# A change to a kernel

A Trainium2 kernel in raw Bass. Each change is traced through the code before it is run; then its result is given, and at the end why.

## The inputs

From the reference program:

~~~python
D_MODEL = 2048
BATCH = 1
SEQ = 256
DEPTH = 1
HEAD_DIM = 128
HA = 8
HA_KV = 2
H_IDX = 16
D_IDX = 64
TOPK_MAX = 256
HB = 8
ROPE_THETA = 500000.0
ROT_A = HEAD_DIM // 4
ROT_IDX = D_IDX // 4
Q_BLOCK = 128
D_FF = -(-8 * D_MODEL // (3 * 256)) * 256
D_PLE = 256
EPS = 1e-6
NEG_INF = float('-inf')
SPLIT_SIZES = (
    HA * HEAD_DIM,
    HA_KV * HEAD_DIM,
    HA_KV * HEAD_DIM,
    H_IDX * D_IDX,
    D_IDX,
    H_IDX,
    HB * HEAD_DIM,
    HB * HEAD_DIM,
    HB * HEAD_DIM,
    HB,
    D_MODEL,
    D_MODEL,
)
N_IN = sum(SPLIT_SIZES)
kernel_name = 'hybrid_dsa_fox_gated_block'
_drawn_inputs = setup_inputs
def setup_inputs(seed: int = 0) -> dict:
    key = jax.random.key(seed)
    ks = jax.random.split(key, 17)
    f32 = jnp.float32
    def normal(k, shape, fan_in):
        return jax.random.normal(k, shape, f32) * fan_in ** -0.5
    def gain(k, shape):
        return 1.0 + 0.05 * jax.random.normal(k, shape, f32)
    wa = HA * HEAD_DIM
    wb = HB * HEAD_DIM
    return {
        'x': jax.random.normal(ks[0], (BATCH, SEQ, D_MODEL), f32),
        'p': jax.random.normal(ks[1], (DEPTH, BATCH, SEQ, D_PLE), f32),
        'positions': jnp.broadcast_to(jnp.arange(SEQ, dtype=jnp.int32), (BATCH, SEQ)),
        'g_mix': gain(ks[2], (DEPTH, D_MODEL)),
        'w_in': normal(ks[3], (DEPTH, D_MODEL, N_IN), D_MODEL),
        'b_f': 1.0 + 0.5 * jax.random.normal(ks[4], (DEPTH, HB), f32),
        'w_o_a': normal(ks[5], (DEPTH, wa, D_MODEL), wa),
        'w_o_b': normal(ks[6], (DEPTH, wb, D_MODEL), wb),
        'w_out': normal(ks[7], (DEPTH, D_MODEL, D_MODEL), D_MODEL),
        'g_ffn': gain(ks[8], (DEPTH, D_MODEL)),
        'w_ffn_gate': normal(ks[9], (DEPTH, D_MODEL, D_FF), D_MODEL),
        'w_ffn_up': normal(ks[10], (DEPTH, D_MODEL, D_FF), D_MODEL),
        'w_ffn_down': normal(ks[11], (DEPTH, D_FF, D_MODEL), D_FF),
        'g_ple': gain(ks[12], (DEPTH, D_MODEL)),
        'w_ple_gate': normal(ks[13], (DEPTH, D_MODEL, D_MODEL), D_MODEL),
        'w_ple_proj': normal(ks[14], (DEPTH, D_PLE, D_MODEL), D_PLE),
        'g_final': gain(ks[15], (D_MODEL,)),
    }
def setup_inputs(seed=0):
    import zlib
    import numpy as np
    out = dict(_drawn_inputs(seed))
    spreads = {}
    factors = {'g_ple': 7.262}
    for name, (base, spread) in spreads.items():
        noise = np.random.default_rng([zlib.crc32(name.encode()), seed]).standard_normal(out[name].shape)
        drawn = base * np.exp(spread * noise) if base else spread * noise
        out[name] = jnp.asarray(drawn.astype(out[name].dtype))
    for name, factor in factors.items():
        out[name] = (out[name] * factor).astype(out[name].dtype)
    return out
~~~

## The kernel

This version passes the check below. Parts that the changes do not touch are left out, as marked.

~~~python
import concourse.bass as bass
from concourse import mybir
F32 = mybir.dt.float32
F32R = mybir.dt.float32r
I32 = mybir.dt.int32
ALU = mybir.AluOpType
ACT = mybir.ActivationFunctionType
AX_X = mybir.AxisListType.X
ds = bass.ds
P = 128
D_MODEL, TOK, D_FF, D_PLE = 2048, 256, 5632, 256
HA, HA_KV, H_IDX, D_IDX, HB, HEAD = 8, 2, 16, 64, 8, 128
# ... lines 13 to 22 left out
WIDE = 512
KW = 2
CHUNK = KC * GROUP
# ... lines 26 to 61 left out
PLE_CH = K_CH + 1
W_SLOTS, H_SLOTS = 12, 6
HALVES = (5, N_FFN - 5)
HALF = HALVES[0]
LAST_UNITS = (HALF - 1, N_FFN - 1)
GROUPS = 3
# ... lines 68 to 77 stand in the diff
I_DOWN_1 = I_REST + MIXED * HALVES[1]
I_PLE = I_DOWN_1 + 2 * STRIPS[1]
I_END = I_PLE + PLE_CH * N_WIDE
def unit_at(u):
    if u == 0:
        return 0
# ... lines 84 to 88 left out
def groups_of_strips(half):
    return [strips_at(half, m) + at for m in range(2) for at in DOWN_AT[half]]
# ... lines 91 to 118 left out
class Count:
# ... lines 120 to 125 left out
    def enter(self, i, steps, first=0):
        self.fixed -= first * steps
        self.start, self.steps, self.moving = self.fixed, steps, i * steps
    def leave(self, end):
        assert self.fixed - self.start == self.steps, self.fixed - self.start
        self.fixed, self.moving = self.start + end * self.steps, 0
def hybrid_layer(nc, c_rows, x, p, positions, g_mix, w_in, b_f, w_o_a, w_o_b, w_out, g_ffn, w_ffn_gate,
# ... lines 133 to 142 left out
    def sb(name, kb, shape, dt=F32):
        return nc.alloc_sbuf_tensor_at(name, [P, *shape], dt, offset=base + int(kb * 1024))
    x_tok = sb("x_tok", 0, [2, D_MODEL])
    heads_o = sb("heads_o", 16, [KT, 2 * TOK], F32R)
    xg = sb("xg", 16, [2, KT, TOK], F32R)
    junk = sb("junk", 16, [2, D_MODEL])
    hn = sb("hn", 48, [KT, 2 * TOK], F32R)
    mixed = sb("mixed", 48, [2, KT, TOK], F32R)
    ff = sb("ff", 48, [2, 4 * HALVES[1], TOK], F32R)
    x_sum = sb("x_sum", 84, [GROUPS, 2, 2, P])
# ... lines 153 to 158 stand in the diff
    h_ring = sb("h_ring", 112, [H_SLOTS, CHUNK], F32R)
    w_ring = sb("w_ring", 136, [W_SLOTS, CHUNK])
    l_ring = sb("l_ring", 136, [W_SLOTS, CHUNK], F32R)
    gates = sb("gates", 80, [2, 2, D_MODEL])
    q_idx = sb("q_idx", 80, [KT_O, TOK])
    rope = sb("rope", 104, [4, 2 * TOK])
# ... lines 165 to 229 left out
    acc = nc.alloc_psum_tensor("acc", [P, 4, 512], F32)
    side = nc.alloc_psum_tensor("side", [P, 4, 512], F32)
# ... lines 232 to 243 left out
    S = nc.alloc_semaphore
# ... lines 245 to 252 left out
    h_split, l_split, chunk_used = S("h_split"), S("l_split"), S("chunk_used")
# ... lines 254 to 276 left out
    t_sum, s_summed, xs_high, xs_ready = map(S, ("t_sum", "s_summed", "xs_high", "xs_ready"))
    d_first, d_step, d_free = S("d_first"), S("d_step"), S("d_free")
# ... lines 279 to 289 left out
    def _(sp):
        for n in range(N_WIDE):
            cols = slice(WIDE * n, WIDE * (n + 1))
            sp.dma_start(x_tok[:, :, cols], x_rows[:, :, cols]).then_inc(x_loaded[n], 16)
# ... lines 294 to 296 left out
        def load(j, src, n=CHUNK):
            parts = src.shape[1]
            sp.dma_start(ws[:, j, 0:n].rearrange("p (t n) -> p t n", t=parts), src).then_inc(w_loaded[j], 16)
# ... lines 300 to 332 left out
        for at, (n, c) in enumerate(OUT_ORDER):
# ... lines 334 to 337 left out
        def load_piece(i, src):
# ... lines 339 to 345 left out
            sp.dma_start(w_ring[:, j, :].rearrange("p (t n) -> p t n", t=src.shape[1]), src).then_inc(ring_loaded[j], 16)
# ... lines 347 to 370 left out
        def load_down(i, half, n, c):
            k = 4 * HALF * half + KW * c
            load_piece(i, wdown_t[:, k:k + KW, WIDE * n:WIDE * (n + 1)])
        def load_strips(half, m):
            i, n, groups = strips_at(half, m), 2 * m, DOWN_GROUPS[half]
            for e in range(5):
                load_down(i + e, half, n, groups + e)
            load_down(i + 5, half, n + 1 - half, (groups, groups + 5)[half])
            load_down(i + 6, half, n, 0)
            if half == 1 and m == 1:
                move_quads(sp, T_PLE, 0)
            load_down(i + 7, half, n + 1, 0)
            load_down(i + 10, half, n, groups + 5 + half)
            load_down(i + 11, half, n, groups + 6 + half)
            load_down(i + 12, half, n, 1)
            load_down(i + 13, half, n + 1, 1)
            if m == 0:
# ... lines 388 to 402 stand in the diff
            load_gate(c - 2, 0, c)
        load_up(4, 0, 2)
        load_up(5, 0, 3)
        load_gate(6, 0, 0)
        load_up(7, 0, 0)
        load_up(10, 0, 4)
# ... lines 409 to 425 left out
        for at, (n, c) in enumerate(PLE_ORDER):
# ... lines 427 to 443 left out
    def _(pool):
# ... lines 445 to 459 left out
        for at in (0, CAT - P):
# ... lines 461 to 467 left out
        for k, t in enumerate((turn, turn_1)):
            chain.step(pool.tensor_scalar(t[:, :, :], ang[:, :, :], 1.0 / two_pi, (0.25, 0.0)[k], ALU.mult, ALU.add))
            chain.step(pool.tensor_scalar(t[:, :, :], t[:, :, :], rounder, None, ALU.add))
            pool.tensor_scalar(t[:, :, :], t[:, :, :], rounder, None, ALU.subtract).then_inc(turns_ready, 1)
        pool.wait_ge(rope_done, 4)
        for e in range(STEPS_IDX):
            pool.wait_ge(dots_done, FREE + e)
            chain.step(pool.tensor_copy(qi_h[:, :], q_idx[:, e, :]))
            pool.tensor_tensor(qi_l[:, :], q_idx[:, e, :], qi_h[:, :].bitcast(F32), ALU.subtract).then_inc(staged, 1)
# ... lines 477 to 491 left out
    def _(act):
        chain = Count(act, act_step)
        def split_high(u, j):
            act.wait_ge(w_loaded[j], 16 * u)
            act.wait_ge(chunk_used, 4 * (u - 1) + j + 1)
            act.activation(hs[:, j, :], ws[:, j, :], ACT.Copy).then_inc(h_split, 1)
        def split_small(j):
            act.wait_ge(small_loaded[j], 2 * 16)
            act.activation(hs[:, j, 0:SMALL], ws_small[:, j, :], ACT.Copy).then_inc(h_split, 1)
        def take_lo(u_done, g, pair, scale=1.0, bank=acc, dst=None, when=None):
            act.wait_ge(chunk_used, 4 * (u_done + 1) if when is None else when)
            dst = lo[:, pair, :] if dst is None else dst
            act.activation(dst.rearrange("p (m n) -> p m n", m=2), bank[:, 2 * pair:2 * pair + 2, TOK:2 * TOK],
                           ACT.Copy, scale=scale).then_inc(lo_ready, 1)
# ... lines 506 to 512 left out
        act.activation(gains[:, 0:KT], side[:, 0, 0:KT], ACT.Copy).then_inc(gain_ready, 1)
# ... lines 514 to 522 left out
        def x_square(b):
            for n in range(N_WIDE):
                act.wait_ge(x_loaded[n], 16)
            act.activation(junk[:, b, :], x_tok[:, b, :], ACT.Square, accum_out=r_tok[:, b:b + 1]).then_inc(x_squares, 1)
# ... lines 527 to 537 left out
        act.activation(r_row[:, :], side[:, 1, 0:TOK], ACT.Copy).then_inc(r_row_ready, 1)
        act.wait_ge(chunk_used, SLOTS)
        act.activation(lo[:, 0, 0:TOK], acc[:, 0, TOK:2 * TOK], ACT.Copy).then_inc(lo_ready, 1)
# ... lines 541 to 548 left out
        act.activation(gains[:, KT:3 * KT], side[:, 0, KT:3 * KT], ACT.Copy).then_inc(more_ready, 1)
# ... lines 550 to 601 left out
        def head_units(u0, head0, pair0):
            with act.Fori(0, 2) as i:
                for e in range(4):
# ... lines 605 to 614 left out
                    act.activation(pt[:, :], side[:, 2, 0:CAT], ACT.Copy).then_inc(pt_ready, 1)
# ... lines 616 to 620 left out
                    act.activation(heads_o[:, ds(tile, 1), 0:TOK], side[:, 3, 0:TOK], ACT.Copy).then_inc(o_high, 1)
# ... lines 622 to 636 left out
        def mixed_high(n):
            act.wait_ge(moved, 16 * MOVES * (T_MIX + n + 1))
            act.activation(in_quads(mixed[:, 0, 4 * n:4 * n + 4, :]), by_tile(t_cols), ACT.Copy).then_inc(mix_high, 1)
# ... lines 640 to 651 left out
        def squares(stage, n):
            act.wait_ge(x_new, 4 * stage + n + 1)
            if stage + n > 0:
                act.wait_ge(x_sq, 8 * stage + 2 * n)
            for b in range(2):
                act.activation(sq[:, b, :], x_tok[:, b, WIDE * n:WIDE * (n + 1)], ACT.Square,
                               accum_out=parts_sq[:, stage, b, n:n + 1]).then_inc(x_sq, 1)
# ... lines 659 to 667 left out
        def piece_high(i):
            j = i % W_SLOTS
            act.wait_ge(ring_loaded[j], 16 * LOADS[i])
            if i >= H_SLOTS:
                act.wait_ge(chunk_used, C_FFN - H_SLOTS + i + 1)
            act.activation(h_ring[:, i % H_SLOTS, :], w_ring[:, j, :], ACT.Copy).then_inc(h_split, 1)
        def piece_highs(first, n):
            for i in range(first, first + n):
                piece_high(i)
        def upper_high(i):
            j, upper = i % W_SLOTS, slice(WIDE, CHUNK)
            act.wait_ge(ring_loaded[j], 16 * LOADS[i])
            act.wait_ge(chunk_used, C_FFN - H_SLOTS + i + 1)
            act.activation(h_ring[:, i % H_SLOTS, upper], w_ring[:, j, upper], ACT.Copy).then_inc(h_split, 1)
        def sums_high(i, sums):
            act.wait_ge(t_sum, sums)
            act.wait_ge(chunk_used, C_FFN - H_SLOTS + i + 1)
            act.activation(h_ring[:, i % H_SLOTS, :], w_ring[:, i % W_SLOTS, :], ACT.Copy).then_inc(h_split, 1)
# ... lines 686 to 691 left out
        for n in range(N_WIDE):
            split_and_move(C_OUT + 8 * n + 4, T_MIX + N_WIDE - 1 + n)
            if n == 0:
                mixed_high(N_WIDE - 1)
                act.wait_ge(p_t, 1)
                act.activation(p_cols[:, :, 0:TOK], side[:, 2, :].rearrange("p (m n) -> p m n", m=2), ACT.Copy).then_inc(p_high, 1)
# ... lines 698 to 704 left out
        def ff_hi(u):
            act.wait_ge(moved, (u + T_FF + 1) * (16 * MOVES))
            t = 4 * (u if u < HALF else u - HALF)
            act.activation(in_quads(ff[:, 0, t:t + 4, :]), by_tile(t_cols), ACT.Copy).then_inc(ff_high, 1)
        def first_highs():
            piece_highs(4, 2)
            act.wait_ge(s_summed, 1)
            act.activation(xs[:, 0, :, :, :], x_sum[:, :, :, :, :], ACT.Copy).then_inc(xs_high, 1)
# ... lines 713 to 722 left out
        def ff_unit(u):
# ... lines 724 to 728 left out
            else:
                summed_high(i + BLOCKS_AT[0])
                piece_highs(i + 8, 2)
                raw_high(i + BLOCKS_AT[1])
                summed_high(i + BLOCKS_AT[1])
                piece_highs(i + 14, 2)
# ... lines 735 to 738 left out
                piece_highs(i + 20, 2)
            piece_high(s)
# ... lines 741 to 743 left out
            act.activation(e_g[:, 0, :], side[:, 0, :], ACT.Copy).then_inc(e_first, 1)
            piece_highs(s + 1, 3)
            act.wait_ge(gate_sum, u + 1)
            for b in range(2):
                ins = act.activation(e_g[:, 2 * b, :], e_g[:, 2 * b, :], ACT.Silu, scale=rms[:, 0, 1, b:b + 1])
            ins.then_inc(ff_silu, 1)
            if last:
                piece_highs(s + 4, 2)
# ... lines 752 to 755 left out
        def strips(half, m):
            i, n = strips_at(half, m), 2 * m
            end = i + STRIPS[half]
            up = end - UP_FROM[half]
            if m == 0:
                act.wait_ge(s_summed, 2 + half)
                dst = (xd_high[:, :, :, :, :], xs[:, 0, :, :, :, :])[half]
                act.activation(dst, d_sum[:, 0:2 + half, :, :, :], ACT.Copy).then_inc(xs_high, 1)
            raw_high(i + DOWN_AT[half][0])
            if m == 0:
                move_quads(act, T_FF + LAST_UNITS[half], 1)
            summed_high(i + DOWN_AT[half][0])
            piece_high(i + 10)
            if m == 0:
                ff_hi(LAST_UNITS[half])
            piece_high(i + 11)
# ... lines 772 to 782 stand in the diff
            piece_highs(up, H_SLOTS)
            act.wait_ge(chunk_used, C_FFN + up)
            if m == 0:
                act.wait_ge(xs_ready, XS_OF[half])
            else:
                act.wait_ge((x_half, x_new)[half], (1, 5)[half])
# ... lines 789 to 802 stand in the diff
                piece_highs(strips_at(0, 1) + 4, 2)
        raw_high(I_REST + BLOCKS_AT[0])
        for u in range(HALF, N_FFN):
            ff_unit(u)
        for m in range(2):
            strips(1, m)
            if m == 0:
                piece_highs(strips_at(1, 1) + 4, 2)
        def ple_gate(n, b):
            act.activation(sig[:, b, :], acc[:, 2 * ((n + 1) % 2) + b, :], ACT.Sigmoid, scale=rms[:, 1, 1, b:b + 1]).then_inc(ple_sig, 1)
        for n in range(N_WIDE):
            i = I_PLE + PLE_CH * n
            if n == 1:
                piece_highs(i + 6, 2)
            elif n > 1:
                piece_highs(i + 4, 4)
            else:
                piece_high(i + 4)
                squares(1, 3)
                act.dma_start(g_out[:, :], g_final.partition_broadcast(P)).then_inc(g_out_loaded, 16)
                piece_highs(i + 5, 2)
                root(1)
                piece_highs(i + 7, 2)
                new_high(1, 3)
                piece_highs(i + 9, 6)
                act.wait_ge(rms_ready, 2)
            if n > 0:
                squares(2, n - 1)
                piece_highs(i + 8, min(5, I_END - i - 8))
# ... lines 832 to 839 left out
        def last_root(b, squares):
            act.wait_ge(x_sq, squares)
# ... lines 842 to 847 left out
        act.activation(sq[:, 0, :], x_tok[:, 0, WIDE * n:], ACT.Square, accum_out=parts_sq[:, 2, 0, n:n + 1]).then_inc(x_sq, 1)
# ... lines 849 to 855 left out
        for n in range(2):
            cols = slice(WIDE * n, WIDE * (n + 1))
            act.activation(out_tok[:, 1, cols], out_tok[:, 1, cols], ACT.Copy, scale=rms[:, 2, 1, 1:2]).then_inc(y_ready_1, 1)
# ... lines 859 to 861 left out
    def _(dve):
        chain = Count(dve, dve_step)
        def split_low(u, j):
            dve.wait_ge(h_split, 4 * u + j + 1)
            dve.tensor_tensor(ls[:, j, :], ws[:, j, :], hs[:, j, :].bitcast(F32), ALU.subtract).then_inc(l_split, 1)
        def split_small(j):
            dve.wait_ge(h_split, j + 1)
            dve.tensor_tensor(ls[:, j, 0:SMALL], ws_small[:, j, :], hs[:, j, 0:SMALL].bitcast(F32), ALU.subtract).then_inc(l_split, 1)
# ... lines 870 to 890 left out
        for t in range(KT // 2):
            dve.wait_ge(hn_high, 2 * t + 2)
            for m in range(2):
                k = 2 * t + m
                dve.scalar_tensor_tensor(hn[:, k, TOK:2 * TOK], x_bank(t)[:, m * TOK:(m + 1) * TOK], gains[:, k:k + 1],
                                         hn[:, k, 0:TOK].bitcast(F32), ALU.mult, ALU.subtract).then_inc(hn_ready, 1)
# ... lines 897 to 917 left out
        dve.tensor_scalar(f_w[F_ROWS, 0, :], s_a[F_ROWS, 0:TOK], bias_f[F_ROWS, 0:1], None, ALU.add).then_inc(f_z, 1)
# ... lines 919 to 934 left out
        for m in range(2):
            dve.tensor_tensor(kib[D_IDX * m:D_IDX * (m + 1), m * TOK:(m + 1) * TOK], s_b[k_rows, 0:TOK],
                              s_b[k_rows, TOK:2 * TOK], ALU.add).then_inc(small_s, 1)
        def split_keys():
            dve.tensor_copy(kib_h[:, :], kib[:, :]).then_inc(small_s, 1)
            dve.wait_ge(small_s, 3)
            dve.tensor_tensor(kib_l[:, :], kib[:, :], kib_h[:, :].bitcast(F32), ALU.subtract).then_inc(small_s, 1)
        def forget_exp():
            dve.wait_ge(f_e, 1)
            dve.tensor_scalar(f_w[F_ROWS, 3, :], f_w[F_ROWS, 2, :], 1.0, None, ALU.add).then_inc(f_l, 1)
        def forget_sums():
# ... lines 946 to 948 left out
            dve.tensor_tensor_scan(c_sum[F_ROWS, :], f_w[F_ROWS, 3, :], f_w[F_ROWS, 2, :], 0.0, ALU.mult, ALU.add).then_inc(f_c, 1)
# ... lines 950 to 955 left out
        def rotate(dst, t, table, swap, mask_rows):
# ... lines 957 to 960 left out
            dve.tensor_tensor(dst[rows], two(t[rows, :]), two(s_b[rows, :]), ALU.add).then_inc(rope_done, 1)
# ... lines 962 to 981 left out
        def indexer_units(u0, dst, scale, step0):
            with dve.Fori(0, 2) as i:
                chain.enter(i, 8)
                for e in range(2):
# ... lines 986 to 989 left out
                    pair, tiles = (u0 + e) % 2, dst[:, ds((e + i * 2) * 2, 2), :]
# ... lines 991 to 993 left out
                    dve.tensor_tensor(tiles, tiles, each_two(r_row), ALU.mult).then_inc(combined, 1)
# ... lines 995 to 1029 left out
        def head_units(u0, head0, per_pass):
            forget = head0 == 0
            with dve.Fori(0, 2) as i:
                chain.enter(i, per_pass)
                for e in range(4):
# ... lines 1035 to 1056 left out
                    dve.tensor_tensor(heads_o[:, ds(tile, 1), TOK:2 * TOK], side[:, 3:4, 0:TOK],
                                      heads_o[:, ds(tile, 1), 0:TOK].bitcast(F32), ALU.subtract).then_inc(o_ready, 1)
# ... lines 1059 to 1097 left out
        def mixed_low(n):
            dve.wait_ge(mix_high, n + 1)
            dve.tensor_tensor(in_quads(mixed[:, 1, 4 * n:4 * n + 4, :]), by_tile(t_cols),
                              in_quads(mixed[:, 0, 4 * n:4 * n + 4, :].bitcast(F32)), ALU.subtract).then_inc(mix_ready, 1)
        for n in range(N_WIDE):
# ... lines 1103 to 1116 left out
            dve.tensor_tensor(mix_b[:, :, :], mix_b[:, :, :], mix_a[:, :, :], ALU.add).then_inc(mix_s, 1)
# ... lines 1118 to 1128 left out
        def new_x(stage, n, pair):
            cols = slice(WIDE * n, WIDE * (n + 1))
            dve.tensor_tensor(x_tok[:, :, cols], acc[:, 2 * pair:2 * pair + 2, :], x_tok[:, :, cols], ALU.add).then_inc(x_new, 1)
            dve.wait_ge(x_new, 4 * stage + n + 1)
            turn_quads(x_tok, WIDE * n)
        def row_sums(stage):
            dve.wait_ge(x_sq, 8 * (stage + 1))
            dve.tensor_reduce(sum_sq[:, stage, :], parts_sq[:, stage, :, :], AX_X, ALU.add).then_inc(sq_sum, 1)
# ... lines 1137 to 1139 left out
        def piece_low(i):
            j = i % W_SLOTS
            dve.wait_ge(h_split, C_FFN + i + 1)
            dve.tensor_tensor(l_ring[:, j, :], w_ring[:, j, :], h_ring[:, i % H_SLOTS, :].bitcast(F32),
                              ALU.subtract).then_inc(l_split, 1)
        def piece_lows(first, n):
            for i in range(first, first + n):
                piece_low(i)
        def upper_low(i):
            j, upper = i % W_SLOTS, slice(WIDE, CHUNK)
            dve.wait_ge(h_split, C_FFN + i + 1)
            dve.tensor_tensor(l_ring[:, j, upper], w_ring[:, j, upper], h_ring[:, i % H_SLOTS, upper].bitcast(F32),
                              ALU.subtract).then_inc(l_split, 1)
        def halves(t):
            return t.rearrange("p (m n) -> p m n", m=2)
        def sums_1_3(i):
# ... lines 1156 to 1160 left out
            dve.tensor_tensor(halves(w_ring[:, t, :]), by_block[:, 0:4:3, :], by_block[:, 2:3, :].broadcast_to([P, 2, WIDE]),
                              ALU.subtract).then_inc(t_sum, 1)
        def sum_2(i):
            dve.wait_ge(chunk_used, C_FFN - W_SLOTS + i + 4)
            dve.wait_ge(t_sum, SUMS_BEFORE[i] + 1)
            dve.tensor_tensor(w_ring[:, (i + 3) % W_SLOTS, 0:WIDE], w_ring[:, (i + 1) % W_SLOTS, WIDE:CHUNK],
                              w_ring[:, (i + 2) % W_SLOTS, 0:WIDE], ALU.add).then_inc(t_sum, 1)
        def sum_4(i):
            t = (i + 3) % W_SLOTS
            dve.wait_ge(t_sum, SUMS_BEFORE[i] + 2)
            dve.tensor_tensor(w_ring[:, t, WIDE:CHUNK], w_ring[:, i % W_SLOTS, WIDE:CHUNK], w_ring[:, t, 0:WIDE],
                              ALU.subtract).then_inc(t_sum, 1)
        def raw_low(i):
            dve.wait_ge(t_sum, SUMS_BEFORE[i] + 3)
            piece_low(i)
# ... lines 1176 to 1183 stand in the diff
            chain.step(dve.tensor_tensor(t[:, :, 0, 1, :], t[:, :, 0, 0, :], t[:, :, 0, 1, :], ALU.subtract))
        def block_sums_1_3(t):
            chain.step(dve.tensor_tensor(t[:, :, 0, 0, :], t[:, :, 1, 1, :], t[:, :, 0, 0, :], ALU.subtract))
            dve.tensor_tensor(t[:, :, 1, 0, :], t[:, :, 1, 0, :], t[:, :, 0, 0, :], ALU.subtract).then_inc(s_summed, 1)
        for n in range(N_WIDE):
            if n < N_WIDE - 1:
                split_chunks(C_OUT + 8 * n + 4, 4)
            else:
                split_chunks(C_OUT + 8 * n + 4, 2)
                sum_parts(x_sum[:, :, :, :, :], xg, GROUPS)
                block_sums_0_2(x_sum[:, :, :, :, :])
                block_sums_1_3(x_sum[:, :, :, :, :])
                split_chunks(C_OUT + 8 * n + 6, 2)
            if n == 0:
                mixed_low(N_WIDE - 1)
                dve.wait_ge(p_high, 1)
                dve.tensor_tensor(p_cols[:, :, TOK:2 * TOK], two(side[:, 2, :]), p_cols[:, :, 0:TOK].bitcast(F32),
                                  ALU.subtract).then_inc(p_ready, 1)
# ... lines 1202 to 1205 left out
            else:
                piece_lows(0, 4)
            dve.wait_ge(chunk_used, C_OUT + OUT_DONE[n])
            new_x(0, n, (n + 1) % 2)
        def ff_low(u):
            dve.wait_ge(ff_high, u + 1)
            t = 4 * (u if u < HALF else u - HALF)
            dve.tensor_tensor(in_quads(ff[:, 1, t:t + 4, :]), by_tile(t_cols),
                              in_quads(ff[:, 0, t:t + 4, :].bitcast(F32)), ALU.subtract).then_inc(ff_ready, 1)
        def up_sums(u):
            dve.wait_ge(chunk_used, C_FFN + unit_end(u))
            dve.tensor_tensor(e_u[:, :, :], e_u[:, :, :], acc[:, 0:2, :], ALU.add).then_inc(up_sum, 1)
        def up_product(u):
            dve.wait_ge(up_sum, u + 1)
            dve.wait_ge(ff_silu, u + 1)
            for b in range(2):
                ins = dve.scalar_tensor_tensor(e_u[:, b, :], e_u[:, b, :], rms[:, 0, 1, b:b + 1], e_g[:, 2 * b, :],
                                               ALU.mult, ALU.mult)
            ins.then_inc(ff_s, 1)
        def first_lows():
# ... lines 1226 to 1230 left out
            dve.wait_ge(xs_high, 1)
            dve.tensor_tensor(xs[:, 1, :, :, :], x_sum[:, :, :, :, :], xs[:, 0, :, :, :].bitcast(F32), ALU.subtract).then_inc(xs_ready, 1)
# ... lines 1233 to 1247 left out
        def ff_unit(u):
# ... lines 1249 to 1277 left out
            steps = 2 * u
            dve.tensor_tensor(e_g[:, 1, :], e_g[:, 0, :], side[:, 1, :], ALU.add).then_inc(e_step, 1)
            dve.wait_ge(e_step, steps + 1)
            dve.tensor_tensor(e_g[:, 2, :], e_g[:, 1, :], side[:, 2, :], ALU.add).then_inc(e_step, 1)
            dve.wait_ge(e_step, steps + 2)
            dve.tensor_tensor(e_u[:, :, :], e_g[:, 1:3, :], side[:, 3:4, :].broadcast_to([P, 2, WIDE]),
                              ALU.subtract).then_inc(e_ready, 1)
            dve.wait_ge(e_ready, u + 1)
            dve.tensor_tensor(e_g[:, 0:3:2, :], e_g[:, 0:3:2, :], acc[:, 2:4, :], ALU.add).then_inc(gate_sum, 1)
            piece_lows(s + 1, 2)
            up_sums(u)
            if last:
                piece_low(s + 3)
                up_product(u)
            else:
                sums_1_3(s + BLOCKS_AT[0])
                piece_low(s + 3)
# ... lines 1295 to 1302 left out
            if u == LAST_UNITS[half] - 2 - half:
                if half == 1:
                    dve.wait_ge(xs_ready, 3)
                dve.wait_ge(ff_ready, u)
                sum_parts(d, ff, GROUPS)
            elif u == LAST_UNITS[half] - 1 - half:
                block_sums_0_2(d)
            elif u == LAST_UNITS[1] - 1:
                block_sums_1_3(d)
        for u in range(HALF):
            ff_unit(u)
        def strips(half, m):
            i, n = strips_at(half, m), 2 * m
            end = i + STRIPS[half]
            up = end - UP_FROM[half]
            evicted = (x_half, x_new)[half]
            lower, upper = (slice(WIDE * (n + e), WIDE * (n + e + 1)) for e in range(2))
            steps = 4 * (2 * half + m)
            if m == 0:
                piece_lows(i + 4, 2)
            first = i + DOWN_AT[half][0]
            sums_1_3(first)
            sum_2(first)
            if m == 0:
                dve.wait_ge(xs_high, XS_OF[half])
                high = (xd_high[:, :, :, :, :], xs[:, 0, :, :, :, :])[half]
                low = (xd_low[:, :, :, :, :], xs[:, 1, :, :, :, :])[half]
                dve.tensor_tensor(low, d_sum[:, 0:2 + half, :, :, :], high.bitcast(F32), ALU.subtract).then_inc(xs_ready, 1)
            sum_4(first)
            raw_low(first)
# ... lines 1333 to 1348 stand in the diff
            if half == 1 and m == 1:
                new_low(1, 1)
# ... lines 1351 to 1377 stand in the diff
            if half == 1:
                dve.wait_ge(x_new, 4 + n + 2)
                turn_quads(x_tok, WIDE * (n + 1))
        for m in range(2):
            strips(0, m)
            if m == 0:
                piece_lows(strips_at(0, 1) + 4, 2)
# ... lines 1385 to 1391 left out
        for m in range(2):
            strips(1, m)
            if m == 0:
                piece_lows(strips_at(1, 1) + 4, 2)
        dve.wait_ge(x_new, 8)
        for n in range(N_WIDE):
# ... lines 1398 to 1400 left out
            if n == 0:
                row_sums(1)
                piece_lows(i + 4, 3)
                inverse(1)
                piece_lows(i + 7, 2)
                new_low(1, 3)
                piece_lows(i + 9, 6)
            elif n == 1:
                piece_lows(i + 6, 2)
            else:
                piece_lows(i + 4, 4)
            if n > 0:
                piece_lows(i + 8, min(5, I_END - i - 8))
            if n < N_WIDE - 1:
# ... lines 1415 to 1417 left out
                dve.tensor_tensor(x_tok[:, :, cols], ple[:, :, :], x_tok[:, :, cols], ALU.add).then_inc(x_new, 1)
# ... lines 1419 to 1421 left out
                for b in range(2):
                    dve.tensor_tensor(out_tok[:, b, cols], x_tok[:, b, cols], g_out[:, cols], ALU.mult).then_inc(y_scaled, 1)
# ... lines 1424 to 1427 left out
        dve.tensor_scalar(so_far[:, :], sum_sq[:, 2, :], 1.0 / D_MODEL, EPS, ALU.mult, ALU.add).then_inc(sq_sum, 1)
        def last_residual(b):
# ... lines 1430 to 1432 left out
            dve.tensor_tensor(x_tok[:, b, cols], ple[:, b, :], x_tok[:, b, cols], ALU.add).then_inc(x_new, 1)
# ... lines 1434 to 1439 left out
        dve.tensor_tensor(out_tok[:, 0, cols], x_tok[:, 0, cols], g_out[:, cols], ALU.mult).then_inc(y_scaled, 1)
        last_inverse(0)
        dve.wait_ge(y_scaled, 2 * N_WIDE - 1)
        for half in range(2):
# ... lines 1444 to 1449 left out
        dve.scalar_tensor_tensor(out_tok[:, 1, cols], x_tok[:, 1, cols], rms[:, 2, 1, 1:2], g_out[:, cols], ALU.mult, ALU.mult).then_inc(y_ready_0, 1)
# ... lines 1451 to 1453 left out
    def _(pe):
        def bank_free(g):
            pe.wait_ge(combined, g - 1)
        def consume(u, j, bank, banks, tiles, src, first, last, width=GROUP):
# ... lines 1458 to 1485 left out
        def unit(u, g, src, pair, between=None, needs=None):
# ... lines 1487 to 1556 left out
        def by_token(at, slot, tiles, src, banks, first, last, width=WIDE):
# ... lines 1558 to 1669 left out
        for at, (n, c) in enumerate(OUT_ORDER):
# ... lines 1671 to 1684 left out
        gate_banks, up_banks = pair_of(acc, 1), pair_of(acc, 0)
        whole, going, second = (True, True), (False, False), (False, True)
        def tiles_of_chunk(c):
            return range(KW * c, KW * (c + 1))
        def product(bank, x, i, half, start, stop):
            at = slice(WIDE * half, WIDE * (half + 1))
            w_h, w_l = h_ring[:, i % H_SLOTS, at], l_ring[:, i % W_SLOTS, at]
# ... lines 1692 to 1696 left out
        def seven_products(i, block, sums, first, last, closes=False, up_free=None):
# ... lines 1698 to 1707 left out
        def block_products(u, g):
            def block(q, b):
                return [xg[:, part, KW * g + q, b * P:(b + 1) * P] for part in range(2)]
            def sums(q, b):
                return [xs[:, part, g, q, b, :] for part in range(2)]
            if g == 0 and u == 0:
                pe.wait_ge(p_ready, 1)
                pe.wait_ge(xs_ready, 1)
            elif g == 0 and u == HALF:
                pe.wait_ge(d_free, 2)
            elif g == 0:
# ... lines 1719 to 1723 left out
                seven_products(unit_at(u) + BLOCKS_AT[g], block, sums, g == 0, g == GROUPS - 1, closes=g == GROUPS - 1, up_free=up_free)
        def strip_products(half, m, g):
            def block(q, b):
                return [ff[:, part, KW * g + q, b * P:(b + 1) * P] for part in range(2)]
            def sums(q, b):
                if half == 0 and g == 2:
# ... lines 1730 to 1742 stand in the diff
            if half == 0:
                seven_products(at, block, sums, g == 0, last, closes=last)
            else:
                seven_products(at, block, sums, g == 0, last, closes=last, up_free=(up_sum, done) if m == 0 else (x_new, 6))
        def ff_unit(u):
            i = unit_at(u)
# ... lines 1749 to 1752 left out
            for c in range(3, 7):
                piece_by_token(i + c - 3, tiles_of_chunk(c), xg, gate_banks, whole if c == 3 else going, False)
            block_products(u, 0)
            piece_by_token(i + 8, tiles_of_chunk(7), xg, gate_banks, going, False)
            piece_by_token(i + 9, tiles_of_chunk(3), xg, up_banks, second, False)
            block_products(u, 1)
            piece_by_token(i + 14, tiles_of_chunk(4), xg, up_banks, going, False)
            piece_by_token(i + 15, tiles_of_chunk(5), xg, up_banks, going, False)
            block_products(u, 2)
            piece_by_token(i + 20, tiles_of_chunk(6), xg, up_banks, going, False)
            piece_by_token(i + 21, tiles_of_chunk(7), xg, up_banks, going, True)
        def gate_chunk(i, c, first=False, last=False):
            piece_by_token(i, tiles_of_chunk(c), xg, gate_banks, whole if first else going, last)
        def up_chunk(i, c, first=False, last=False):
            piece_by_token(i, tiles_of_chunk(c), xg, up_banks, whole if first else going, last)
        pe.wait_ge(x_new, 3)
        pe.wait_ge(xg_ready, 12)
        gate_chunk(0, 2, first=True)
# ... lines 1771 to 1773 left out
        up_chunk(4, 2, first=True)
# ... lines 1775 to 1786 left out
        def down_chunk(i, half, m, c, banks, first, last):
            if m == 0:
                pe.wait_ge(ff_ready, HALF * half + (KW * c + 1) // 4 + 1)
            piece_by_token(i, tiles_of_chunk(c), ff, banks, first, last)
        def strips(half, m):
            i, groups = strips_at(half, m), DOWN_GROUPS[half]
            end = i + STRIPS[half]
# ... lines 1794 to 1797 left out
            for e in range(5):
                down_chunk(i + e, half, m, groups + e, gate_banks, whole if e == 0 else going, False)
            if half == 0:
                pe.wait_ge(*((up_sum, HALF) if m == 0 else (x_half, 2)))
                down_chunk(i + 5, half, m, groups, up_banks, whole, False)
            else:
                down_chunk(i + 5, half, m, groups + 5, gate_banks, going, False)
            strip_products(half, m, 0)
            down_chunk(i + 10, half, m, groups + 5 + half, gate_banks, going, False)
            down_chunk(i + 11, half, m, groups + 6 + half, gate_banks, going, False)
            strip_products(half, m, 1)
# ... lines 1809 to 1817 stand in the diff
        for m in range(2):
            strips(0, m)
        for u in range(HALF, N_FFN):
            ff_unit(u)
        for m in range(2):
            strips(1, m)
        for at, (n, c) in enumerate(PLE_ORDER[0:len(PLE_ORDER) - CLOSING]):
            i, pair = I_PLE + at, (n + 1) % 2
            if c == 0:
                if n < 2:
                    pe.wait_ge(x_new, 7 + n)
                else:
# ... lines 1830 to 1835 stand in the diff
                    pe.wait_ge(xg_ready, KT + KW * c)
                piece_by_token(i, tiles_of_chunk(c - 1), xg, pair_of(acc, pair), whole if c == 1 else going, c == K_CH)
        closing_chunks(I_END - PLE_CH, range(PLE_CH - CLOSING, PLE_CH), xg, pair_of(acc, N_WIDE % 2))
    block.__exit__(None, None, None)
def rope_constants():
    import numpy as np
# ... lines 1842 to 1845 left out
        half = rot // 2
        for at in starts:
# ... lines 1848 to 1868 left out
~~~

## The check

Each version is built for the chip and then run in the instruction-level simulator with its race detector on. The run must end, and the outputs must be finite and agree with the reference within bounds. A version can fail by a data race, a semaphore race, a deadlock, NaN or inf, wrong values, a read of memory that it has not written, or a refusal by the build. The simulator fills memory that was never written with NaN and refuses most reads of bytes that still belong to an earlier tile.

## Change 1, to the kernel above

~~~diff
--- before.py
+++ after.py
@@ -68,10 +68,10 @@
 FIRST_AT, BLOCKS_AT = (6, 12), (4, 10, 16)
 FIRST, MIXED = 2 * K_CH + 2 * len(FIRST_AT), 2 * K_CH + 2 * GROUPS
 DOWN_CH = tuple(2 * units for units in HALVES)
-DOWN_GROUPS = (3, 3)
-DOWN_AT = ((6, 12, 17), (6, 12, 18))
+DOWN_GROUPS = (3, 4)
+DOWN_AT = ((6, 12, 17), (6, 12, 18, 24))
 STRIPS = tuple(2 * (DOWN_CH[half] + DOWN_GROUPS[half]) for half in range(2))
-UP_FROM = (5, 8)
+UP_FROM = (5, 4)
 XS_OF = (2, 4)
 I_DOWN_0 = FIRST + MIXED * (HALF - 1)
 I_REST = I_DOWN_0 + 2 * STRIPS[0]
@@ -153,6 +153,9 @@
     xs = sb("xs", 96, [2, GROUPS, 2, 2, P], F32R)
     xd_high = sb("xd_high", 68, [2, 2, 2, P], F32R)
     xd_low = sb("xd_low", 92, [2, 2, 2, P], F32R)
+    d_last = sb("d_last", 28, [1, 2, 2, P])
+    xd_last = sb("xd_last", 30, [2, 2, P], F32R)
+    xd_last_low = sb("xd_last_low", 44, [2, 2, P], F32R)
     xd_more = sb("xd_more", 184, [2, 2, 2, P], F32R)
     d_sum = sb("d_sum", 198, [GROUPS, 2, 2, P])
     e_g = sb("e_g", 188, [3, WIDE])
@@ -388,15 +391,18 @@
                 move_quads(sp, T_FF + LAST_UNITS[half], 0)
             elif half == 1:
                 move_quads(sp, T_PLE + 1, 0)
-            if half == 0:
-                load_down(i + 16, half, n + 1, groups + 1)
-            else:
-                load_down(i + 16, half, n, 11)
-                load_down(i + 17, half, n + 1, groups)
+            load_down(i + 16, half, n + 1, groups + 1 - half)
+            if half == 1:
+                load_down(i + 17, half, n + 1, groups + 1)
                 if m == 1:
                     move_quads(sp, T_PLE + 1, 1)
             load_down(i + DOWN_AT[half][2], half, n, 2)
             load_down(i + DOWN_AT[half][2] + 1, half, n + 1, 2)
+            if half == 1:
+                load_down(i + 22, half, n + 1, groups + 2)
+                load_down(i + 23, half, n + 1, groups + 3)
+                load_down(i + 24, half, n, 3)
+                load_down(i + 25, half, n + 1, 3)
             for e in range(UP_FROM[half]):
                 load_down(i + STRIPS[half] - UP_FROM[half] + e, half, n + 1, DOWN_CH[half] - UP_FROM[half] + e)
         for c in range(2, 6):
@@ -772,11 +778,16 @@
             for at in DOWN_AT[half][1:]:
                 raw_high(i + at)
                 summed_high(i + at)
-                if at != DOWN_AT[half][2]:
-                    piece_highs(i + at + 4, DOWN_AT[half][2] - at - 4)
+                if at == 12:
+                    piece_highs(i + 16, 1 + half)
                     if half == 0 and m == 0:
                         act.wait_ge(ff_ready, HALF)
                         act.activation(xd_more[:, 0, :, :, :], d_sum[:, 2, :, :, :], ACT.Copy).then_inc(xs_high, 1)
+                    elif m == 0:
+                        act.wait_ge(s_summed, 4)
+                        act.activation(xd_last[:, :, :], d_last[:, 0, :, :, :], ACT.Copy).then_inc(xs_high, 1)
+                elif at == 18:
+                    piece_highs(i + 22, 2)
             if half == 1 and m == 1:
                 new_high(1, 1)
                 squares(1, 1)
@@ -789,14 +800,17 @@
                 if half == 1:
                     act.wait_ge(x_sq, 12)
             act.activation(e_g[:, 0, :], side[:, 0, :], ACT.Copy).then_inc(d_first, 1)
-            if half == 1:
-                piece_highs(up + H_SLOTS, 3)
+            if half == 0:
+                piece_high(end + 1)
+            else:
                 move_quads(act, T_PLE + n, 1)
-                squares(1, n)
-            piece_highs(end + 1, 2)
+            piece_high(end + 2)
             if half == 1:
                 new_high(1, n)
             piece_high(end + 3)
+            if half == 1:
+                act.wait_ge(d_step, 4 * (2 * half + m + 1))
+                squares(1, n)
         for m in range(2):
             strips(0, m)
             if m == 0:
@@ -1176,8 +1190,8 @@
             upper_low(i + 1)
         def summed_low(i):
             piece_lows(i + 2, 2)
-        def sum_parts(t, src, groups):
-            tiles = src[:, 0, 0:2 * groups, :].bitcast(F32), src[:, 1, 0:2 * groups, :].bitcast(F32)
+        def sum_parts(t, src, groups, first=0):
+            tiles = [src[:, part, 2 * first:2 * (first + groups), :].bitcast(F32) for part in range(2)]
             chain.step(dve.tensor_tensor(t.rearrange("p g k b n -> p (g k) (b n)"), *tiles, ALU.add))
         def block_sums_0_2(t):
             chain.step(dve.tensor_tensor(t[:, :, 1, 1, :], t[:, :, 0, 1, :], t[:, :, 1, 1, :], ALU.add))
@@ -1333,16 +1347,24 @@
             summed_low(first)
             if m == 0:
                 ff_low(LAST_UNITS[half])
+            if half == 1 and m == 0:
+                sum_parts(d_last[:, :, :, :, :], ff, 1, 3)
+                block_sums_0_2(d_last[:, :, :, :, :])
+                block_sums_1_3(d_last[:, :, :, :, :])
             for at in DOWN_AT[half][1:]:
                 sums_1_3(i + at)
-                if at != DOWN_AT[0][2]:
+                if at != 17:
                     piece_low(i + at - 2)
                 sum_2(i + at)
                 piece_low(i + at - 1)
                 sum_4(i + at)
                 raw_low(i + at)
                 summed_low(i + at)
-                if half == 0 and m == 0 and at != DOWN_AT[0][2]:
+                if half == 1 and m == 0 and at == 12:
+                    dve.wait_ge(xs_high, 5)
+                    dve.tensor_tensor(xd_last_low[:, :, :], d_last[:, 0, :, :, :], xd_last[:, :, :].bitcast(F32),
+                                      ALU.subtract).then_inc(xs_ready, 1)
+                elif half == 0 and m == 0 and at == 12:
                     dve.wait_ge(xs_high, 3)
                     dve.tensor_tensor(xd_more[:, 1, :, :, :], d_sum[:, 2, :, :, :], xd_more[:, 0, :, :, :].bitcast(F32),
                                       ALU.subtract).then_inc(xs_ready, 1)
@@ -1351,27 +1373,25 @@
             piece_lows(up, H_SLOTS)
             dve.wait_ge(d_first, 2 * half + m + 1)
             dve.tensor_tensor(e_g[:, 1, :], e_g[:, 0, :], side[:, 1, :], ALU.add).then_inc(d_step, 1)
-            piece_low(up + 6)
             dve.wait_ge(d_step, steps + 1)
             dve.tensor_tensor(e_g[:, 2, :], e_g[:, 1, :], side[:, 2, :], ALU.add).then_inc(d_step, 1)
-            piece_low(up + 7)
             dve.wait_ge(d_step, steps + 2)
             dve.tensor_tensor(x_tok[:, :, lower], e_g[:, 0:3:2, :], x_tok[:, :, lower], ALU.add).then_inc(d_step, 1)
-            dve.tensor_tensor(x_tok[:, :, upper], e_g[:, 1:3, :], x_tok[:, :, upper], ALU.add).then_inc(d_step, 1)
-            if half == 1:
-                piece_low(end)
-            dve.wait_ge(d_step, steps + 4)
-            dve.tensor_tensor(x_tok[:, :, upper], x_tok[:, :, upper], side[:, 3:4, :].broadcast_to([P, 2, WIDE]),
-                              ALU.subtract).then_inc(d_free, 1)
+            if half == 0:
+                piece_low(end + 1)
+            dve.wait_ge(d_step, steps + 3)
             dve.tensor_tensor(x_tok[:, :, lower], acc[:, 2:4, :], x_tok[:, :, lower], ALU.add).then_inc(evicted, 1)
             if half == 1:
                 dve.wait_ge(x_new, 4 + n + 1)
                 turn_quads(x_tok, WIDE * n)
-            if half == 0:
-                piece_low(end + 3)
-            else:
-                piece_lows(end + 1, 3)
+            dve.tensor_tensor(x_tok[:, :, upper], e_g[:, 1:3, :], x_tok[:, :, upper], ALU.add).then_inc(d_step, 1)
+            piece_low(end + 2)
+            dve.wait_ge(d_step, steps + 4)
+            dve.tensor_tensor(x_tok[:, :, upper], x_tok[:, :, upper], side[:, 3:4, :].broadcast_to([P, 2, WIDE]),
+                              ALU.subtract).then_inc(d_free, 1)
+            if half == 1:
                 new_low(1, n)
+            piece_low(end + 3)
             dve.wait_ge(d_free, 2 * half + m + 1)
             dve.wait_ge(chunk_used, C_FFN + end)
             dve.tensor_tensor(x_tok[:, :, upper], acc[:, 0:2, :], x_tok[:, :, upper], ALU.add).then_inc(evicted, 1)
@@ -1730,13 +1750,15 @@
                     return [xd_more[:, part, q, b, :] for part in range(2)]
                 if half == 0:
                     return [xd[:, g, q, b, :] for xd in (xd_high, xd_low)]
+                if g == 3:
+                    return [xd[:, q, b, :] for xd in (xd_last, xd_last_low)]
                 return [xs[:, part, g, q, b, :] for part in range(2)]
             done = LAST_UNITS[half] + 1
             if g == 0 and m == 0:
                 pe.wait_ge(e_ready, done)
                 pe.wait_ge(xs_ready, XS_OF[half])
-            elif g == 2 and m == 0 and half == 0:
-                pe.wait_ge(xs_ready, 3)
+            elif g == 2 + half and m == 0:
+                pe.wait_ge(xs_ready, 3 + 2 * half)
             elif g == 0:
                 pe.wait_ge(d_free, 2 * half + 1)
             at, last = strips_at(half, m) + DOWN_AT[half][g], g == DOWN_GROUPS[half] - 1
@@ -1809,9 +1831,13 @@
             if half == 0:
                 down_chunk(i + 16, half, m, groups + 1, up_banks, going, False)
             else:
-                down_chunk(i + 16, half, m, 11, gate_banks, going, False)
-                down_chunk(i + 17, half, m, groups, up_banks, second, False)
+                down_chunk(i + 16, half, m, groups, up_banks, second, False)
+                down_chunk(i + 17, half, m, groups + 1, up_banks, going, False)
             strip_products(half, m, 2)
+            if half == 1:
+                down_chunk(i + 22, half, m, groups + 2, up_banks, going, False)
+                down_chunk(i + 23, half, m, groups + 3, up_banks, going, False)
+                strip_products(half, m, 3)
             for e in range(UP_FROM[half]):
                 c = DOWN_CH[half] - UP_FROM[half] + e
                 down_chunk(end - UP_FROM[half] + e, half, m, c, up_banks, going, e == UP_FROM[half] - 1)
@@ -1830,6 +1856,7 @@
                     pe.wait_ge(ple_out, n - 1)
                 if n == 0:
                     pe.wait_ge(p_ready, 1)
+                    pe.wait_ge(d_free, 4)
                 piece_by_token(i, range(KT_PLE), p_cols, pair_of(side, pair), whole, True)
             else:
                 if n == 0:
~~~

### Trace

1. The hunks in order.
 - Constants: `DOWN_GROUPS[1]` 3→4, `DOWN_AT[1]` gains 24, `UP_FROM[1]` 8→4; `STRIPS`, `I_PLE` and `I_END` follow.
 - Buffers: `d_last` at 28 KiB, `xd_last` at 30, `xd_last_low` at 44.
 - SP: `load_strips` slots 16, 17 and 22 to 25.
 - ACT loop: pieces 16/17 and 22/23, the `xd_last` copy, `s_summed`, `xs_high`.
 - ACT tail: pieces after `up`, `squares(1, n)` moved behind a `d_step` wait.
 - DVE `sum_parts`: argument `first`.
 - DVE loop: `d_last` sums, `xd_last_low`, `xs_ready`.
 - DVE tail: lower eviction moved ahead of the upper correction; `d_step`, `d_free`, `x_new`.
 - PE: group 3 sums and `xs_ready` 5; chunk schedule; `d_free` 4 before the first PLE chunk.

2. Constants. D_FF 5632 gives `N_FFN` 11, so `HALVES` is (5, 6) and `DOWN_CH` (10, 12). `STRIPS` becomes (26, 32): 24 loaded chunks plus 8 slots in half 1. With `K_CH` 8, FIRST is 20, MIXED 22, `I_DOWN_0` 108, `I_REST` 160, `I_DOWN_1` 292, `I_PLE` 356. Could a pair of raw slots wrap the 12-slot ring? Groups of m=0 start at 298, 304, 310, 316, slots 10, 4, 10, 4; m=1 at 330, 336, 342, 348, slots 6, 0, 6, 0. None starts at slot 11. The bodies of `LOADS` and `SUMS_BEFORE` are left out; `groups_of_strips` does iterate `DOWN_AT`.

3. Do loads and PE agree for half 1, groups = 4?
 - SP lower: slots 0 to 4 hold chunks 4 to 8, slot 5 chunk 9, slots 10 and 11 chunks 10 and 11; groups 0 to 3 at 6, 12, 18, 24.
 - SP upper: 16→4, 17→5, 22→6, 23→7, 28..31→8..11.
 - PE uses `groups + 5` = 9, `groups + 5 + half` = 10, `groups + 6 + half` = 11 on the gate banks and 4, 5, 6, 7, 8..11 on the up banks.
 Every chunk occurs once per strip. `second` is still on the first plain up chunk, after group 0. Half 0 keeps 16→`groups + 1`. This agrees.

4. Piece order on `h_split` and `l_split`, which must run in index order.
 - ACT half 1: 6..9, 10, 11, 12..15, then `piece_highs(i + 16, 1 + half)` gives 16, 17; 18..21; 22, 23; 24..27; `piece_highs(up, H_SLOTS)` gives 28..33, where 33 is end+1; then end+2, end+3.
 - DVE: `at - 2` and `at - 1` give 10/11, 16/17, 22/23; then up..up+5, end+2, end+3.
 - Half 0: 16, then 17..20, up = 21..26, then end+1, end+2, end+3 on both; at 17 DVE skips `at - 2`.
 The orders match and continue at end+4 (`strips_at(1, 1) + 4`, or `I_PLE + 4`).

5. The new buffers lie inside `xg` (16 to 48 KiB, 1 KiB per tile). `d_last` takes bytes of part 0 tiles 12, 13; `xd_last` part 0 tiles 14, 15; `xd_last_low` part 1 tiles 12, 13. Does the PE still read them for unit 10? Its last chunks are 6 and 7 at `i + 20`, `i + 21`. DVE `up_sums(u)` waits `chunk_used, C_FFN + unit_end(u)` in `ff_unit(10)`, before `strips(1, 0)`. The Trainium skill's TensorE page says matmuls start and complete in program order, so that count covers the reads. ACT writes `xd_last` only behind `act.wait_ge(s_summed, 4)`, which follows that wait.

6. Who overwrites them later? `new_high(1, n)` for n = 0, 1, 2 presumably fills four tiles per n, as `mixed_high` does (body left out), so tiles 0 to 11. Tiles 12 to 15 belong to `new_high(1, 3)` in the PLE loop, after `piece_high(I_PLE + 4)`, whose wait is `chunk_used >= C_FFN + I_PLE - 1`. Group 3 of m=1 ends at chunk `I_PLE - 5`, so its reads are done. DVE's read of `d_last` precedes `xs_ready` 5, which the PE waited for, so it is ordered too. `new_low(1, 3)` follows `new_high(1, 3)`.

7. Contents of `d_last`. `sum_parts(..., ff, 1, 3)` takes tiles 6 and 7 of both parts, [P, 2, 256], against "p (g k) (b n)" = [P, 2, 256]. They belong to unit 6; DVE waited `ff_ready` 7 at u = 7. `block_sums_0_2` and `block_sums_1_3` write every block in place, and the last increments `s_summed`. ACT copies [P, 2, 2, 128] into `xd_last`; operands for matmul are F32R and are written as such. `xd_last[:, :, :]` omits the last dimension, giving the whole view.

8. Counts. `s_summed`: x 1, half 0 2, half 1 3, last 4. `xs_high`: 1, 2, 3, 4, then 5. `xs_ready`: 1, 2, 3, 4, then 5. The PE's `g == 2 + half` with `3 + 2 * half` gives 3 for half 0 group 2, and 5 for half 1 group 3. One engine increments each. Can the new waits cycle? ACT's `xs_high` 5 comes after piece 17, which needs PE through i+11; that needs lows to 11 and `ff_ready` 11. `ff_low(10)` stands ahead of the `at` loop on DVE, and `ff_hi(10)` after piece 10, which needs PE through i+4 (chunk 8, `ff_ready` 10, unit 9). It closes, provided `ff_low(9)` runs in `ff_unit(10)`, as the strips calling only `LAST_UNITS` implies.

9. DVE tail. d_step +1, +2, +3 (lower), wait +3, then `acc[:, 2:4]` into lower and `evicted`; then upper +4, wait +4, subtract `side[:, 3:4]`, `d_free`. Each x_tok read follows the wait on its previous write. The eviction count no longer implies that `side` is free: who relied on that?
 - PE m=1 group 0 waits `d_free, 2 * half + 1`; u = HALF waits `d_free, 2`.
 - PLE n=0 writes side banks 2, 3 after `x_new` 7, and now also `d_free, 4`. n=1 waits `x_new` 8, which DVE gives only after `d_free` 4.
 - ACT's next `e_g[:, 0, :]` waits for the lower count, which follows both reads of `e_g[:, 0]`.

10. `squares(1, n)`: `sq`'s address is left out; the `x_sq` 12 wait before the `e_g` write suggests it shares bytes with `e_g`. Could it overwrite `e_g[:, 1:3]` before the upper add? `act.wait_ge(d_step, 4 * (2 * half + m + 1))` is 12 for m=0 and 16 for m=1, exactly steps + 4. In m=1 `squares(1, 1)` waits `x_new` 6, after `d_free`. That hazard is covered.

11. Deadlock in the tail. ACT after `d_first` runs `move_quads(act, T_PLE + n, 1)`, needing DVE's turn of lower, which needs only `d_first`. DVE's `piece_low(end + 2)` needs ACT's `piece_high(end + 2)`, which needs PE through end-4; lows to end+1 are issued. `new_high(1, 0)` needs SP's half of the move, issued after load end+6, whose slot held end-6, finished before `up`. `new_low` follows `new_high`, and both then do end+3. For m=1 the SP half stands in the left-out PLE loads; PE can finish end-1 by then, as in the old order. No cycle appears.

12. Timing of the read of `side` by ACT: `chunk_used, C_FFN + up` with up = i+28; group 3 closes at i+27. For half 0 up = i+21 after 17..20. Side and gate banks are closed by then, while the PE continues only in acc banks 0 and 1, so no bank collision follows.

13. Weighing: no fault found. The riskiest new access is the scratch in `xg` tiles 12 to 15, closed by `up_sums`'s `chunk_used` wait before and by `piece_high(I_PLE + 4)` after. Next is the early lower eviction, closed by `d_free, 4` and the `d_step` wait. What remains are left-out address and load-count lines. The forecast is a pass.

Verdict before the run: it passes the check (chance of passing: 85 in 100).

### Result

The version passed the check.

## Why change 1 passed

A near version failed with a data race:

~~~text
PsumBankConflict: PSUM bank conflict (core 0): DVE READ(side) and the earlier PE WRITE(side) both use PSUM bank 7, partitions 0-31, and nothing orders them: the earlier instruction is PE instruction #6206 and engine DVE is only synchronized with PE instructions through #6158.
Prior Instruction I-15127 :  PE Matmult out=[dt.float32@side_set+1536:[[2048, 128], [1, 512]]] in=[dt.float32r@l_ring_68_set+8704:[[12288, 128], [1, 512]], dt.float32r@p_cols_110_set+640:[[1024, 128], [1, 128]]] start_tensor_calc=False stop_tensor_calc=True tile_size=(128, 128) tile_position=(0, 0)  update:S[chunk_used]++1
[cut]
~~~

From that version to this one:

~~~diff
--- before.py
+++ after.py
@@ -1857,4 +1857,5 @@
                 if n == 0:
                     pe.wait_ge(p_ready, 1)
+                    pe.wait_ge(d_free, 4)
                 piece_by_token(i, range(KT_PLE), p_cols, pair_of(side, pair), whole, True)
             else:
~~~

The change breaks most easily where the PE first reuses `side` after the last strip. DVE now evicts the lower columns before correcting the upper ones. So at half 1, m = 1 it raises `x_new` to 7 before `side[:, 3:4, :]` is read by the subtraction that increments `d_free`. Without the added line, the PE's first PLE chunk waits `x_new` 7 + 0 = 7 and `p_ready` 1, which DVE raised before the strips, then writes `pair_of(side, 1)`, banks 2 and 3 of `side`. `pe.wait_ge(d_free, 4)` closes it: each of the four strips adds one to `d_free`, so 4 means the last read is done.

The near version lacks just that line. Its message names DVE READ(side) against a PE write at `side_set+1536`. 1536 is 3 × 512, the fourth bank of `side`, reported as bank 7. The write's operand `p_cols` marks it as the PLE projection. DVE was synchronized with the PE only through #6158, while the write is #6206.

Before the change, DVE issued that subtraction ahead of the lower eviction, so `x_new` 7 came after the read. The deciding rule is in the message and the Trainium skill's PSUM page: two engines may not touch one bank and quadrant unordered. On a chip the near version could collide; not run.

The trace in hindsight. The forecast was right. Step 9 decided it: it asked which waits had relied on the old eviction order, and named `d_free, 4` for PLE n = 0 and `x_new` 8 for n = 1. Steps 6 (the `new_high` body), 8 (`ff_low(9)`), 10 (the address of `sq`) and 11 (SP's half of the move) rested partly on left-out lines. The pass shows no fault in the simulator for any of them.

To carry over. When an eviction that raises a shared progress count is moved ahead of another read of PSUM, list every wait on that count and check that each later writer of the bank also waits for the moved read.
